# A change to a kernel

A Trainium2 kernel in raw Bass. Each change is traced through the code before it is run; then its result is given, and at the end why.

## The inputs

From the reference program:

~~~python
D_MODEL = 1024
BATCH = 1
SEQ = 512
DEPTH = 2
CHUNK = 64
N_META = 16
N_A_LAYERS = DEPTH // 2
N_B_LAYERS = DEPTH - N_A_LAYERS
S5_GROUP = 16
S5_GROUPS = D_MODEL // S5_GROUP
S5_STATE = 64
S5_MIN_STEP = 1e-3
S5_MAX_STEP = 1e-1
N_HEADS = 16
N_KV_HEADS = 4
HEAD_DIM = 64
GQ = N_HEADS // N_KV_HEADS
WINDOW = 128
WINDOW_CHUNKS = WINDOW // CHUNK
FFN_DIM = 2816
CONV_WIDTH = 3
RMS_EPS = 1e-6
NEG_INF = -1e30
kernel_name = 'yoco_s5_swa_sink_convffn_meta'
_drawn_inputs = setup_inputs
def setup_inputs(seed: int = 0) -> dict:
    key = jax.random.key(seed)
    ks = jax.random.split(key, 24)
    nrm = jax.random.normal
    f32 = jnp.float32
    D, F, G, P, Hc = D_MODEL, FFN_DIM, S5_GROUPS, S5_STATE, S5_GROUP
    qd, kvd = N_HEADS * HEAD_DIM, 2 * N_KV_HEADS * HEAD_DIM
    n_idx = jnp.arange(P, dtype=f32)
    return {
        'x': nrm(ks[0], (BATCH, SEQ, D), f32),
        'meta': nrm(ks[1], (N_META, D), f32),
        's5_norm': 1.0 + 0.02 * nrm(ks[2], (N_A_LAYERS, D), f32),
        's5_lambda_re': -0.5 + 0.01 * nrm(ks[3], (N_A_LAYERS, G, P), f32),
        's5_lambda_im': math.pi * n_idx + 0.01 * nrm(ks[4], (N_A_LAYERS, G, P), f32),
        's5_log_step': jax.random.uniform(ks[5], (N_A_LAYERS, G), f32, math.log(S5_MIN_STEP), math.log(S5_MAX_STEP)),
        's5_b_re': nrm(ks[6], (N_A_LAYERS, G, P, Hc), f32) * (2 * Hc) ** -0.5,
        's5_b_im': nrm(ks[7], (N_A_LAYERS, G, P, Hc), f32) * (2 * Hc) ** -0.5,
        's5_c_re': nrm(ks[8], (N_A_LAYERS, G, Hc, P), f32) * (2 * P) ** -0.5,
        's5_c_im': nrm(ks[9], (N_A_LAYERS, G, Hc, P), f32) * (2 * P) ** -0.5,
        's5_d': nrm(ks[10], (N_A_LAYERS, D), f32),
        's5_w_glu': nrm(ks[11], (N_A_LAYERS, D, 2 * D), f32) * D ** -0.5,
        'kv_norm': 1.0 + 0.02 * nrm(ks[12], (D,), f32),
        'w_kv': nrm(ks[13], (D, kvd), f32) * D ** -0.5,
        'attn_norm': 1.0 + 0.02 * nrm(ks[14], (N_B_LAYERS, D), f32),
        'w_q': nrm(ks[15], (N_B_LAYERS, D, qd), f32) * D ** -0.5,
        'sinks': 0.5 * nrm(ks[16], (N_B_LAYERS, N_HEADS), f32),
        'w_o': nrm(ks[17], (N_B_LAYERS, qd, D), f32) * qd ** -0.5,
        'ffn_norm': 1.0 + 0.02 * nrm(ks[18], (DEPTH, D), f32),
        'ffn_w_up': nrm(ks[19], (DEPTH, D, 2 * F), f32) * D ** -0.5,
        'ffn_conv': nrm(ks[20], (DEPTH, CONV_WIDTH, 2 * F), f32) * CONV_WIDTH ** -0.5,
        'ffn_w_down': nrm(ks[21], (DEPTH, F, D), f32) * F ** -0.5,
        'final_norm': 1.0 + 0.02 * nrm(ks[22], (D,), f32),
    }
def setup_inputs(seed=0):
    import zlib
    import numpy as np
    out = dict(_drawn_inputs(seed))
    spreads = {}
    factors = {'s5_norm': 5.671,
     's5_lambda_re': 8.0,
     's5_b_re': 2.898,
     's5_b_im': 2.92,
     's5_c_re': 2.888,
     's5_c_im': 2.876,
     'kv_norm': 8.0,
     'attn_norm': 8.0,
     'sinks': 4.288,
     'ffn_norm': 2.784,
     'final_norm': 2.825}
    for name, (base, spread) in spreads.items():
        noise = np.random.default_rng([zlib.crc32(name.encode()), seed]).standard_normal(out[name].shape)
        drawn = base * np.exp(spread * noise) if base else spread * noise
        out[name] = __import__('jax').numpy.asarray(drawn.astype(out[name].dtype))
    for name, factor in factors.items():
        out[name] = (out[name] * factor).astype(out[name].dtype)
    return out
~~~

## The kernel

This version passes the check below. Parts that the changes do not touch are left out, as marked.

~~~python
from contextlib import ExitStack
import numpy as np
import concourse.bass as bass
from concourse import mybir
F32 = mybir.dt.float32
F32R = mybir.dt.float32r
I32 = mybir.dt.int32
ACT = mybir.ActivationFunctionType
ALU = mybir.AluOpType
AX = mybir.AxisListType
P = 128
D = 1024
# ... lines 13 to 16 left out
KD = D // P
FFN = 2816
KF = FFN // P
EPS = 1e-6
G, S, HC = 64, 64, 16
T = 8
NC = L // T
PAIRS = G // 2
POOL_MAPS = 6
V_COL = 512 - 7 * (NC - 1)
SP_ROWS = 4
NV = NC - 1
MID_C = NV // 2
TH = T * HC
# ... lines 31 to 50 left out
MAGIC = 1.5 * 2.0 ** 23
TURN = 6.283185
NB = 4
KC = KD // 2
DN = (6, 6, 5, 5)
W_AT = (0, 6, 12, 17)
S_GLU = 0
# ... lines 58 to 79 left out
    def link(self, ins):
        self.did(ins)
        self.sync()
# ... lines 83 to 88 left out
def trunk(nc, x, meta, s5_norm, s5_lambda_re, s5_lambda_im, s5_log_step, s5_b_re, s5_b_im, s5_c_re, s5_c_im,
# ... lines 90 to 96 left out
    class Zone:
        def __init__(self, col, cols):
            self.col, self.end = col, col + cols
        def put(self, name, cols, dtype=F32):
            assert self.col + cols <= self.end, (name, self.col + cols - self.end)
            t = at(name, self.col, cols, dtype)
            self.col += (cols + 7) // 8 * 8
            return t
# ... lines 105 to 110 left out
    Z_B = Z_A + 2 * KD * L
    Z_C = Z_B + 2 * KF * L
# ... lines 113 to 148 left out
    za = Zone(Z_A, 2 * KD * L)
    xc = za.put("xc", T * D)
# ... lines 151 to 153 left out
    zb = Zone(Z_B, 2 * KF * L)
    u5 = zb.put("u5", G * NC)[:].rearrange("p (g c) -> p g c", g=G)
    cpow = [zb.put(f"cpow{r}", PAIRS * (T + 1) * HC)[:].rearrange("p (q k h) -> p q k h", q=PAIRS, k=T + 1)
            for r in range(2)]
    toep = zb.put("toep", G * TH)[:].rearrange("p (g c) -> p g c", g=G)
    zst = zb.put("zst", 3 * 8 * NC)[:].rearrange("p (u r q c) -> p u r q c", u=3, r=2, q=4)
    Z_ZST = zb.col - 3 * 8 * NC
    ltmp = [at(f"ltmp{n}", Z_ZST + 512 * n, 512) for n in range(2)]
    junk = at("junk", Z_B, 2 * D)
    Z_TOEP = Z_B + G * NC + 2 * PAIRS * (T + 1) * HC
    xn = at("xn", Z_TOEP, G * TH)[:].rearrange("p (g t h) -> p g t h", g=G, t=T)
    xt = at("xt", Z_TOEP, 4 * D)
    xt_meta = at("xt_meta", Z_B + G * NC + PAIRS * (T + 1) * HC, D)
    zc = Zone(Z_C, C_COLS)
    phase = zc.put("phase", PAIRS * 3 * NV)[:].rearrange("p (q r c) -> p q r c", q=PAIRS, r=3)
    after = lambda r: phase[:, :, r, MID_C + 1:NV]
    before = lambda r: phase[:, :, r, 0:MID_C][:, :, ::-1]
    zprod = zc.put("zprod", 8 * NV)[:].rearrange("p (r q c) -> p r q c", r=2, q=4)
# ... lines 172 to 174 left out
    turn8 = zc.put("turn8", PAIRS)
    chunk8 = zc.put("chunk8", MID_C)
    ptmp = zc.put("ptmp", 4 * TH)
    ssq5 = zc.put("ssq5", T)
    rst5 = zc.put("rst5", T)
    dgain = zc.put("dgain", KD)
    cg = [t[:].rearrange("p (q h) -> p q h", q=PAIRS)
          for t in (at("cg0", Z_ZST + 1024, 512), at("cg1", Z_C + PAIRS * 3 * NV, 512))]
    zp = Zone(Z_C, PAIRS * 3 * NV)
    pm = {n: zp.put("pm_" + n, PAIRS) for n in ("lr", "li", "step", "ar", "th", "v", "n", "f", "q", "m", "a", "b",
                                                "mag", "s", "c", "d", "cr", "ci")}
    pi = zp.put("pm_int", PAIRS, I32)
    chunk_int = zp.put("chunk_int", MID_C, I32)
    zp = Zone(Z_C + 1024, PAIRS * 3 * NV - 1024)
    lrow = zp.put("lrow", P)
    irow = zp.put("irow", P)
    lst = zp.put("lst", 2)
    g5row = zp.put("g5row", PAIRS * HC)
    pick = zp.put("pick", P)
    zh = Zone(Z_H, KD * L)
    rhot = zh.put("rhot", PAIRS * NV)[:].rearrange("p (q c) -> p q c", q=PAIRS)
    win_t = at("win_t", Z_H + 4 * L, 2 * 2 * 4 * TH)[:].rearrange("p (b r q t h) -> p b r q t h", b=2, r=2, q=4, t=T)
    gy = x_raw.rearrange("p k (n x c) -> p k n x c", n=4, x=2)
    zh = Zone(Z_H, KD * L)
# ... lines 199 to 203 left out
    kern = [at(f"kern{n}", pads(Z_SPL)[n], 2 * TH - HC) for n in range(2)]
    same = at("same", pads(Z_SPL)[0] + 2 * TH - HC, HC)
    skip = at("skip", pads(Z_RAW)[0], KD * HC)[:].rearrange("p (k h) -> p k h", k=KD)
    kern_scratch = nc.dram_tensor("kern_scratch", (8, 8, HC, 2 * TH - HC), F32, kind="Internal").ap()
    gelu_scratch = nc.dram_tensor("gelu_scratch", (8, P, 8, NC), F32, kind="Internal").ap()
# ... lines 209 to 212 left out
    zc = Zone(Z_C, C_COLS)
# ... lines 214 to 222 left out
    zc = Zone(Z_C + 3 * L + 2 * L, 2 * L + 2 * L)
# ... lines 224 to 249 left out
    glu_v = s5_w_glu[0].rearrange("(k p) c -> p k c", p=P)
# ... lines 251 to 254 left out
    with ctx:
        sem = lambda name: ctx.enter_context(nc.semaphore(name))
        slot = [ctx.enter_context(nc.psum_tensor(f"slot{n}", [P, 2, 512], F32)) for n in range(4)]
# ... lines 258 to 264 left out
        act_chain, dve_chain, pool_chain = sem("act_chain"), sem("dve_chain"), sem("pool_chain")
        consts_set, par_in, rows_in, crow_in, b_in, c_in, g5_in = (
            sem(n) for n in ("consts_set", "par_in", "rows_in", "crow_in", "b_in", "c_in", "g5_in"))
        x_in = [sem(f"x_in{n}") for n in range(2)]
        first_full, first_copied = sem("first_full"), sem("first_copied")
        PAR_FULL, GAIN_FULL, C_FULL, ROWS_FULL, B_FULL, CONV_FULL, U_FULL = range(1, 8)
        C_COPIED, ROWS_COPIED, CONV_COPIED, U_COPIED = 2, 3, 4, 5
        angles_ready, sincos_ready, lpow_ready, args_ready, turns_ready, ssq5_ready, rst5_ready, xn_ready = (
            sem(n) for n in ("angles_ready", "sincos_ready", "lpow_ready", "args_ready", "turns_ready", "ssq5_ready",
                             "rst5_ready", "xn_ready"))
        bbar_ready, bpad_zero, bpad_ready, rhot_ready = (
            sem(n) for n in ("bbar_ready", "bpad_zero", "bpad_ready", "rhot_ready"))
# ... lines 277 to 309 left out
        block = ctx.enter_context(nc.Block())
        flat = lambda n: slot[n][:, :, :].rearrange("p a n -> p (a n)")
        PAR = [slot[2][:, 1, n * PAIRS:(n + 1) * PAIRS] for n in range(3)]
# ... lines 313 to 319 stand in the diff
        bank_of, at_bank = {}, 0
        for name in banks:
            if name[0] == "y" and name[-1] == "a" and at_bank % 2:
# ... lines 323 to 329 left out
        v_of = lambda b: flat(b % 2)[:, V_COL:V_COL + 8 * NV]
# ... lines 331 to 351 left out
        def _(sp):
# ... lines 353 to 359 left out
            dma(xc[0:2, :], meta.rearrange("(c t) d -> c (t d)", t=T)).then_inc(x_in[0], 16)
            def input_in(n):
                cols = slice(n * T // 4 * D, (n + 1) * T // 4 * D)
                dma(xc[2:NC, cols], x[0].rearrange("(c t) d -> c (t d)", t=T)[:, cols]).then_inc(x_in[n // 2], 16)
# ... lines 364 to 370 left out
            sp.wait_ge(x_in[1], 32)
# ... lines 372 to 375 left out
            def load(buf, src, nk, split):
                if split is not None:
                    sp.wait_ge(hi_done, split)
                    sp.wait_ge(lo_done, split)
                dma(buffer_of(raw_all, buf, nk).rearrange("p (k c) -> p k c", k=nk), src).then_inc(raw_landed[buf], 16)
            def half(w, n, col):
                return w[:, n * KC:(n + 1) * KC, bass.ds(col, P)]
            for n in range(4):
                load(n, half(glu_v, n % 2, n // 2 * D), KC, None)
# ... lines 385 to 387 left out
            def gelu_in(k):
                sp.wait_ge(gy_out[k % 4], 16 * (k // 4 + 1))
                gelu_rows(sp, k, range(SP_ROWS))
            def stream_in(k):
                dma(xt[:, :].rearrange("p (n d) -> p n d", n=4)[:, :, k * P:(k + 1) * P],
                    x[0].rearrange("(n p) d -> p n d", p=P)[:, :, k * P:(k + 1) * P]).then_inc(x_in[k // 4], 16)
            for b in range(4):
                sp.wait_ge(first_full, U_FULL + b)
                kernel_in(b)
            sp.wait_ge(first_full, U_FULL + 7)
# ... lines 398 to 415 stand in the diff
                    for n in range(4):
                        split = sp.snap(i * 4 + (base + n - 3))
                        load(n, half(w, n % 2, cols[n // 2]), KC, split)
            def down(w, base):
                with sp.Fori(0, KD) as i:
                    col = sp.snap(i * P)
                    for n in range(4):
                        split = sp.snap(i * 4 + (base + n - 3))
                        load(n, w[:, W_AT[n]:W_AT[n] + DN[n], bass.ds(col, P)], DN[n], split)
            def one_stream(w, tiles, base):
                with sp.Fori(0, tiles // 2) as i:
                    cols = [sp.snap(i * (2 * P) + n * P) for n in range(2)]
# ... lines 428 to 434 stand in the diff
            for n in range(4):
                load(n, half(q_v, n % 2, n // 2 * P), KC, S_Q + n - 3)
            for a in range(2):
                sp.wait_ge(kv_evicted, a + 1)
                dma(k_scratch[2 * a:2 * a + 2].rearrange("t d n -> (t d) n"), kvt[:, a, :]).then_inc(k_written, 16)
            def k_load(j, scored):
# ... lines 441 to 443 left out
                for half in range(2):
                    rows = slice(half * CH, (half + 1) * CH)
# ... lines 446 to 449 left out
                    dma(kcur[rows, :, BAND:KEYS],
                        kj[:, None, 0:META].to_broadcast([HD, NQ, META])).then_inc(k_in, 16)
# ... lines 452 to 485 left out
        def _(act):
# ... lines 487 to 502 left out
            def gelu_in(k):
                act.wait_ge(gy_out[k % 4], 16 * (k // 4 + 1))
                gelu_rows(act, k, range(SP_ROWS, 8))
            def kernel_out(b):
                act.wait_ge(kern_ready, b + 1)
                act.dma_start(kern_scratch[b].rearrange("g h c -> (g h) c"), kern[b % 2][:, :]
                              ).then_inc(kern_out[b % 2], 16)
# ... lines 510 to 528 left out
            def sink_rows():
                act.wait_ge(crow_in, 32)
                for half in range(2):
                    part = slice(half * CH, (half + 1) * CH)
                    for other in range(2):
                        run(sink[part, other * HP:(other + 1) * HP],
                            sinkrow[part, :].rearrange("p (a b) -> p a b", b=2)[:, :, half ^ other], ACT.Copy)
            def squares(t):
                if t == 0:
                    act.wait_ge(x_in[0], 48)
                if t == T // 2:
                    act.wait_ge(x_in[1], 32)
# ... lines 541 to 544 left out
            def input_copy(b):
                act.wait_ge(first_full, U_FULL + b)
                run(u5[:, 8 * b:8 * (b + 1), :].rearrange("p (a g) c -> p a (g c)", a=2),
                    slot[b % 2][:, :, 0:4 * NC], ACT.Copy).then_inc(first_copied, 1)
            def input_map(b):
                for r in range(2):
                    name = f"w{b}{'ab'[r]}"
                    bank_wait(act, name)
                    run(win[b][:, r].rearrange("p q s -> p (q s)"), in_bank(name), ACT.Copy).then_inc(win_copied, 1)
            def kernels(b):
                if b == 0:
                    act.wait_ge(consts_set, 4)
                if b >= 2:
                    act.wait_ge(kern_out[b % 2], 16 * (b // 2))
                name = f"g{b}"
                bank_wait(act, name)
                run(kern[b % 2][:, TH - HC:], in_bank(name)[:, 0:TH], ACT.Copy).then_inc(kern_ready, 1)
            def padded_b():
                act.wait_ge(bpad_zero, 1)
                act.wait_ge(bbar_ready, 1)
# ... lines 565 to 568 left out
            def turns(step):
                if step == 0:
                    act.wait_ge(args_ready, 1)
                    run(after(1), after(2), ACT.Sin, scale=-TURN)
                    chain.link(run(after(0), after(2), ACT.Sin, scale=0.5 * TURN))
                elif step == 1:
                    chain.link(run(after(0), after(0), ACT.Square))
                    chain.link(run(after(0), after(0), ACT.Copy, scale=-2.0, bias=1.0))
            def mirror(half):
                q16 = slice(half * PAIRS // 2, (half + 1) * PAIRS // 2)
                run(before(0)[:, q16], after(0)[:, q16], ACT.Copy)
                run(before(1)[:, q16], after(1)[:, q16], ACT.Copy, scale=-1.0)
                run(before(2)[:, q16], after(1)[:, q16], ACT.Copy)
                run(after(2)[:, q16], after(1)[:, q16], ACT.Copy, scale=-1.0).then_inc(turns_ready, 1)
            def decay(first, last):
                run(rhot[:, first:last, 1:NV], rho[:, first:last, None].to_broadcast([P, last - first, NV - 1]), ACT.Copy
                    ).then_inc(rhot_ready, 1)
            def gelu(k):
                for x in range(2):
                    bank_wait(act, f"y{k}{'ab'[x]}")
                ins = run(gy[:, k].rearrange("p n x c -> p x n c"),
                          slot[2][:, :, 0:4 * NC].rearrange("p x (n c) -> p x n c", n=4), ACT.Gelu_apprx_tanh)
# ... lines 591 to 596 left out
            def stream(k):
                act.wait_ge(h_full, k + 1)
                run(h[:, k, 0:META + 2 * P], slot[2 + k % 2][:, 0, 0:META + 2 * P], ACT.Copy)
                run(h[:, k, META + 2 * P:L], slot[2 + k % 2][:, 1, 0:2 * P], ACT.Copy).then_inc(h_copied[k % 2], 1)
            act.wait_ge(consts_set, 1)
# ... lines 602 to 607 stand in the diff
            run(ssq5[0:NC, :], ssq5[0:NC, :], ACT.Sqrt, scale=1.0 / D, bias=eps[0:NC, :]).then_inc(ssq5_ready, 1)
            conv_rows()
            act.wait_ge(rst5_ready, 1)
            for t in range(T):
                run(xn[0:NC, :, t, :], xc[0:NC, t * D:(t + 1) * D].rearrange("c (g h) -> c g h", g=G), ACT.Copy,
                    scale=rst5[0:NC, t:t + 1]).then_inc(xn_ready, 1)
            act.wait_ge(xn_ready, T)
            input_map(0)
# ... lines 616 to 635 stand in the diff
            kernel_out(1)
            input_map(4)
            kernels(2)
            kernel_out(2)
            input_map(5)
# ... lines 641 to 656 stand in the diff
                        if n == 2:
                            act.wait_ge(win_pool, 8 - POOL_MAPS)
                            act.wait_ge(win_dve, POOL_MAPS)
                        run(buffer_of(w_hi_all, n, KC), buffer_of(raw_all, n, KC), ACT.Copy).then_inc(hi_done, 1)
                if b >= 1:
                    gelu_in(b - 1)
                if b >= 3:
                    glu_operand(b - 3)
            gelu_in(7)
            for k in range(5, KD):
                glu_operand(k)
            for k in (0, 2, 4, 6):
                stream(k)
# ... lines 670 to 678 left out
            def rms(p):
                act.wait_ge(stat_full[p], 1)
                run(halves(rinv[:, :]), acc_of(3), ACT.Sqrt, scale=1.0 / D, bias=eps[:, :]).then_inc(stat_read[p], 1)
            def gate(m, par):
                act.wait_ge(slab_used, m * 4 + (S_GLU + 4))
# ... lines 684 to 823 left out
            run(rinv[:, 0:4], slot[3][:, 1, 0:4], ACT.Sqrt, scale=1.0 / D, bias=eps[:, :]).then_inc(fin_rms, 1)
# ... lines 825 to 828 left out
        def _(pe):
# ... lines 830 to 834 left out
            pe.wait_ge(consts_set, 2)
# ... lines 836 to 838 left out
            for t in range(2):
                ins = mm(PAR[2][t * S:(t + 1) * S], lst[0:PAIRS, t:t + 1].to_broadcast([PAIRS, S]),
# ... lines 841 to 865 left out
                ins = tr(ROWS[:, 7 * KD + n * 4 * KF:7 * KD + (n + 1) * 4 * KF], crow[0:4 * KF, n * P:(n + 1) * P],
                         ident[0:4 * KF, 0:4 * KF])
            ins.then_inc(first_full, 1)
# ... lines 869 to 874 stand in the diff
                             xn[0:NC, 8 * b + n].rearrange("c t h -> c (t h)"), ident[0:NC, 0:NC])
                ins.then_inc(first_full, 1)
            def input_map(b):
                pe.wait_ge(*((win_dve, b + 1) if b < POOL_MAPS else (win_pool, b + 1 - POOL_MAPS)))
                if b == 0:
                    pe.wait_ge(first_copied, CONV_COPIED)
                for r in range(2):
                    ps = begin_bank(f"w{b}{'ab'[r]}")
                    for q in range(4):
                        ins = tr(ps[:, q * P:(q + 1) * P], win_t[:, b % 2, r, q].rearrange("p t h -> p (t h)"),
                                 ident[:, :])
                    ins.then_inc(bank_full, 1)
            def additions(b):
                for x in "ab":
                    bank_gone(pe, f"w{b}{x}")
                if b < 2:
                    pe.wait_ge(first_copied, U_COPIED + 7)
                else:
                    pe.wait_ge(z_ready, b - 1)
                for q in range(4):
                    for r in range(2):
                        for t in range(2):
                            col = V_COL + (r * 4 + q) * NV
                            ins = mm(flat(b % 2)[t * S:(t + 1) * S, col:col + NV],
                                     win[b][:, r, q, t * S:(t + 1) * S],
                                     u5[:, 2 * (4 * b + q) + t, 0:NV], start=True, stop=True)
                ins.then_inc(v_full, 1)
            def kernels(b):
                pe.wait_ge(skip_ready, 1)
                pe.wait_ge(bpad_ready, 1)
                pe.wait_ge(cpow_ready, b + 1)
                ps = begin_bank(f"g{b}")
                rows = lambda n: slice(n * 2 * HC, (n + 1) * 2 * HC)
                for r in range(2):
                    for n in range(4):
                        mm(ps[rows(n), 0:TH], bpad[r][:, 4 * b + n].rearrange("p g h -> p (g h)"),
                           cpow[r][:, 4 * b + n, 0:T, :].rearrange("p k h -> p (k h)"), start=r == 0, stop=False)
                for n in range(4):
                    ins = mm(ps[rows(n), 0:HC], ident[:, rows(n)], skip[:, b, :], start=False, stop=True)
                ins.then_inc(bank_full, 1)
            def outputs(k):
                pe.wait_ge(toep_in[k], 16 * T)
                pe.wait_ge(z_ready, k + 1)
                ps = [begin_bank(f"y{k}{x}") for x in "ab"]
                for n in range(4):
                    o = lambda x, rows: ps[x][rows, n * NC:(n + 1) * NC]
                    for x in range(2):
                        g = 8 * k + 2 * n + x
                        for rows in (slice(0, S), slice(S, P)):
                            mm(o(x, rows), toep[:, g, rows], u5[:, g, :], start=True, stop=False)
                    for r in range(2):
                        for x in range(2):
                            part = slice(x * S, (x + 1) * S)
                            w = cpow[r][part, 4 * k + n, 1:T + 1, :].rearrange("p k h -> p (k h)")
                            for rows in (slice(0, S), slice(S, P)):
                                ins = mm(o(x, rows), w[:, rows], zst[part, k % 3, r, n, :], start=False, stop=r == 1)
                            if n == 3 and r == 1:
# ... lines 932 to 937 stand in the diff
                elif k == 1:
                    pe.wait_ge(z_ready, 8)
                else:
                    pe.wait_ge(h_copied[k % 2], k // 2)
                tr(ps[:, 0, 0:META], xt_meta[0:META, k * P:(k + 1) * P], ident[0:META, 0:META])
                for n in range(4):
                    col = (META, META + P, 0, P)[n]
                    ins = tr(ps[:, n // 2, col:col + P], xt[:, n * D + k * P:n * D + (k + 1) * P], ident[:, :])
                ins.then_inc(h_full, 1)
            input_map(0)
            inputs(0)
            inputs(1)
            kernels(0)
            input_map(1)
            inputs(2)
            inputs(3)
            input_map(2)
            inputs(4)
            inputs(5)
            input_map(3)
            inputs(6)
            inputs(7)
            additions(0)
            additions(1)
            kernels(1)
            input_map(4)
            kernels(2)
            input_map(5)
# ... lines 966 to 986 stand in the diff
            def slab(s, chunks, buf, dst, x_hi, x_lo, ready=None, part=None, tokens=ALL_TOKENS, used=(1,) * 4):
                nk = sum(chunks)
                start, stop = part or (0, nk)
                k = 0
                for c, tiles_in_c in enumerate(chunks):
                    for kc in range(tiles_in_c):
                        if start <= k < stop:
# ... lines 994 to 999 left out
                            for n, (w, xx) in enumerate(((hi, x_hi), (hi, x_lo), (lo, x_hi))):
                                for half, (a, b) in enumerate(tokens):
                                    ins = mm(slot[dst][:, half, 0:b - a], w, xx[:, k, a:b],
# ... lines 1003 to 1011 left out
            def statistics(p):
                pe.wait_ge(acc_done[p], KD)
                for half in range(2):
                    ins = mm(slot[3][:, half, 0:HALF], ones[:, :], acc[:, half * HALF:(half + 1) * HALF],
# ... lines 1016 to 1020 left out
            def glu_pair(m, e):
                def column(q, part=None, used=(1, 1)):
                    slab(m * 4 + (S_GLU + 2 * q), (KC, KC), 2 * q, 2 * e + q, xg_hi, xg_lo,
                         ready=glu_ready if isinstance(m, int) and m == 0 and q == 0 else None, part=part, used=used)
                if isinstance(m, int) and m == 0:
                    for q in range(2):
                        pe.wait_ge(z_ready, 7 + q)
                        column(q, (0, KC), ((1, 0), (0, 0))[q])
# ... lines 1029 to 1034 stand in the diff
                        pe.wait_ge(h_copied[q], KD // 2)
                    elif q == 0:
# ... lines 1037 to 1045 stand in the diff
                for e in range(2):
                    glu_pair(pe.snap(i * 2 + e), e)
            def up(p, base, before, slot_free, tokens):
                def tile(m):
# ... lines 1050 to 1231 left out
        def _(dve):
            chain = Chain(dve, dve_chain)
            tt, ts, stt = nc.vector.tensor_tensor, nc.vector.tensor_scalar, nc.vector.scalar_tensor_tensor
# ... lines 1235 to 1262 left out
            for hp in range(HP):
                for half in range(2):
                    for other in range(2):
                        nc.vector.memset(negslope[half * CH:(half + 1) * CH, other * HP + hp:other * HP + hp + 1],
                                         -float(2.0 ** (-8.0 * (2 * hp + (half ^ other) + 1) / HEADS)))
# ... lines 1268 to 1272 left out
            ts(a["lr"], PAR[0], -1e-4, None, ALU.min)
            exp_small(a["step"], PAR[2], a["v"], a["n"], a["f"], a["q"], pi[:, :])
            tt(a["ar"], a["lr"], a["step"], ALU.mult)
            link(tt(a["th"], a["li"], a["step"], ALU.mult))
            ts(a["n"], a["th"], float(1 / (2 * np.pi)), MAGIC, ALU.mult, ALU.add)
            link(ts(a["m"], a["th"], float(8 / (2 * np.pi)), MAGIC, ALU.mult, ALU.add))
            ts(a["n"], a["n"], MAGIC, None, ALU.subtract)
            link(ts(a["m"], a["m"], MAGIC, None, ALU.subtract))
            stt(a["a"], a["n"], -PI2_A, a["th"], ALU.mult, ALU.add)
            link(stt(turn8[:, :], a["m"], -PI2_A / 8, a["th"], ALU.mult, ALU.add))
            for part in (PI2_B, PI2_C):
                stt(a["a"], a["n"], -part, a["a"], ALU.mult, ALU.add)
                link(stt(turn8[:, :], a["m"], -part / 8, turn8[:, :], ALU.mult, ALU.add))
            ts(a["a"], a["a"], -PI_IN, PI_IN, ALU.max, ALU.min).then_inc(angles_ready, 1)
            exp_small(a["mag"], a["ar"], a["v"], a["n"], a["f"], a["q"], pi[:, :])
# ... lines 1288 to 1291 left out
            link(tt(a["d"], a["d"], a["th"], ALU.add))
            lam = [lpow[r][:, 1, :] for r in range(2)]
            dve.wait_ge(sincos_ready, 1)
            tt(lam[0], a["mag"], a["c"], ALU.mult)
            link(tt(lam[1], a["mag"], a["s"], ALU.mult))
            ltmp_of = lambda n: [ltmp[r][:, 0:n * PAIRS].rearrange("p (k q) -> p k q", k=n) for r in range(2)]
# ... lines 1298 to 1305 stand in the diff
            tt(a["a"], lam[1], a["li"], ALU.mult)
            tt(a["ci"], lam[1], a["lr"], ALU.mult)
            link(tt(a["b"], a["n"], a["li"], ALU.mult))
            tt(a["cr"], a["cr"], a["a"], ALU.add)
            link(tt(a["ci"], a["ci"], a["b"], ALU.subtract))
# ... lines 1311 to 1313 left out
            for r in range(2):
                ins = tt(cg[r], coef[r][:, :, None].to_broadcast([P, PAIRS, HC]), GAIN, ALU.mult)
            link(ins)
# ... lines 1317 to 1339 stand in the diff
                lp = [own[0][:, r * T * PAIRS:(r + 1) * T * PAIRS].rearrange("p (k q) -> p k q", k=T)
                      [:, T - 1::-1, 4 * b:4 * b + 4].rearrange("p t q -> p q t")[:, :, :, None]
                      .to_broadcast([P, 4, T, HC]) for r in range(2)]
                bb = [bbar[r][:, 4 * b:4 * b + 4, None, :].to_broadcast([P, 4, T, HC]) for r in range(2)]
                tmp = own[1].rearrange("p (q t h) -> p q t h", q=4, t=T)
                o = [win_t[:, b % 2, r] for r in range(2)]
                tt(o[0], lp[0], bb[0], ALU.mult)
                tt(o[1], lp[0], bb[1], ALU.mult)
                link(tt(tmp, lp[1], bb[1], ALU.mult))
                link(tt(o[0], o[0], tmp, ALU.subtract))
                link(tt(tmp, lp[1], bb[0], ALU.mult))
                tt(o[1], o[1], tmp, ALU.add).then_inc(win_dve, 1)
                dve.wait_ge(win_dve, b + 1)
            def states(b):
# ... lines 1354 to 1360 left out
                v, o = shaped(v_of(b)), shaped(flat(3)[:, 0:8 * NV])
                cos = phase[:, q4, 0, :][:, None].to_broadcast([P, 2, 4, NV])
                sines = lambda planes: phase[:, q4, planes, :].rearrange("p q r c -> p r q c")
                tt(zprod, v, cos, ALU.mult)
                link(tt(o, v[:, ::-1], sines(slice(1, 3)), ALU.mult))
                link(tt(v, zprod, o, ALU.add))
                for r in range(2):
                    ins = nc.vector.tensor_tensor_scan(
                        flat(3)[:, r * 4 * NV:(r + 1) * 4 * NV], rhot[:, q4, :].rearrange("p q c -> p (q c)"),
                        v_of(b)[:, r * 4 * NV:(r + 1) * 4 * NV], 0.0, ALU.mult, ALU.add)
# ... lines 1371 to 1375 left out
                tt(zst[:, b % 3, :, :, 1:NC], zprod, v, ALU.add).then_inc(z_ready, 1)
            def glu_x_low(k):
                dve.wait_ge(glu_x_hi, k + 1)
                tt(xg_lo[:, k, :], x_raw[:, k, :], f32(xg_hi[:, k, :]), ALU.subtract).then_inc(glu_x_lo, 1)
            def stream(k):
# ... lines 1381 to 1389 stand in the diff
            for k in range(KD):
                glu_x_low(k)
            for k in (1, 3, 5, 7):
                stream(k)
            def update(p, m, e, g, last_slab):
# ... lines 1395 to 1397 left out
                tt(hm, product(e), hm, ALU.add).then_inc(h_done[p], 1)
                if g is not None:
                    dve.wait_ge(x_hi_done[p], m + 1)
                    stt(tile_of(xa_lo, m), tile_of(h, m), column(gain(g), m), f32(tile_of(xa_hi, m)),
                        ALU.mult, ALU.subtract).then_inc(x_lo_done[p], 1)
            def inverse_rms(p, scaled=False):
                dve.wait_ge(stat_read[p], 1)
                nc.vector.reciprocal(rinv[:, :], rinv[:, :]).then_inc(rinv_ready[p], 1)
                dve.wait_ge(rinv_ready[p], 1)
                if scaled:
                    ts(rinv8[:, :], rinv[:, :], HD ** -0.5, None, ALU.mult).then_inc(rinv_ready[p], 1)
# ... lines 1409 to 1416 left out
            def up_x_low(m):
                dve.wait_ge(x_hi_done["glu"], m + 1)
                stt(tile_of(xa_lo, m), tile_of(h, m), column(gain(G_FFN[0]), m), f32(tile_of(xa_hi, m)),
                    ALU.mult, ALU.subtract).then_inc(x_lo_done["glu"], 1)
            def glu(m, e):
# ... lines 1422 to 1424 left out
                tt(tile_of(h, m).rearrange("p (c t) -> p c t", t=T), tile_of(h, m).rearrange("p (c t) -> p c t", t=T),
                   sig[:, e, :].rearrange("p (t c) -> p c t", t=T), ALU.add).then_inc(h_done["glu"], 1)
# ... lines 1427 to 1470 left out
            def attention():
                inverse_rms("dn0", scaled=True)
                dve.wait_ge(rinv_ready["dn0"], 2)
                for q in range(4):
                    dve.wait_ge(slab_used, S_KV + 2 * q + 2)
                    tt(halves(kvt[:, q, :]), acc_of(q), halves(rinv[:, :]), ALU.mult).then_inc(kv_evicted, 1)
                    for k in range(2 * q, 2 * q + 2):
                        dve.wait_ge(xq_hi_done, k + 1)
                        stt(xq_lo[:, k, :], h[:, k, :], gain(G_ATT)[:, k:k + 1], f32(xq_hi[:, k, :]),
                            ALU.mult, ALU.subtract).then_inc(xq_lo_done, 1)
# ... lines 1481 to 1491 left out
                def heads(hp, e, ahead):
# ... lines 1493 to 1501 left out
                    def denominators(t):
# ... lines 1503 to 1505 left out
                        nc.vector.reciprocal(rden[:, e, three], rden[:, e, three]).then_inc(rden_ready, 1)
# ... lines 1507 to 1550 left out
            def out_update(m, e):
# ... lines 1552 to 1555 left out
                ts(sig[:, e, :], tile_of(h, m), column(gain(G_FIN), m), None, ALU.mult).then_inc(hg_done, 1)
            loop_2(KD, out_update)
            dve.wait_ge(fin_rms, 1)
            nc.vector.reciprocal(rinv[:, 0:4], rinv[:, 0:4]).then_inc(fin_rinv, 1)
            dve.wait_ge(fin_rinv, 1)
            dve.wait_ge(ot_copied, KD)
            for n in (1, 3):
                ts(otok[:, n, :], otok[:, n, :], rinv[:, n:n + 1], None, ALU.mult).then_inc(scaled_dve, 1)
        @block.gpsimd
        def _(pool):
            chain = Chain(pool, pool_chain)
            link = chain.link
            tt, ts, memset = nc.gpsimd.tensor_tensor, nc.gpsimd.tensor_scalar, nc.gpsimd.memset
# ... lines 1569 to 1572 left out
            memset(eps[:, :], EPS).then_inc(consts_set, 1)
            pool.wait_ge(consts_set, 1)
            nc.gpsimd.tensor_copy(pick[0:2, :].rearrange("p (t s) -> p t s", t=2),
                                  ident[0:2, 0:2, None].to_broadcast([2, 2, S])).then_inc(consts_set, 1)
            link(nc.gpsimd.iota(chunk_int[:, :], pattern=[[T, MID_C]], base=T, channel_multiplier=0))
            nc.gpsimd.tensor_copy(chunk8[:, :], chunk_int[:, :]).then_inc(consts_set, 1)
# ... lines 1579 to 1587 left out
            tt(same[:, :], same[:, :], blocks[:, 7], ALU.add).then_inc(consts_set, 1)
            pool.wait_ge(first_copied, ROWS_COPIED)
            link(tt(dgain[:, :], gains[:, 5 * KD:6 * KD], gains[:, 6 * KD:7 * KD], ALU.mult))
            tt(skip, dgain[:, :, None].to_broadcast([P, KD, HC]), same[:, None, :].to_broadcast([P, KD, HC]), ALU.mult
# ... lines 1592 to 1594 left out
            def output_maps(b):
                q4 = slice(4 * b, 4 * b + 4)
                c0 = [cpow[r][:, q4, 0, None, :].to_broadcast([P, 4, T, HC]) for r in range(2)]
                lp = [lpow[r][:, 1:T + 1, q4].rearrange("p k q -> p q k")[:, :, :, None].to_broadcast([P, 4, T, HC])
                      for r in range(2)]
                o = [cpow[r][:, q4, 1:T + 1, :] for r in range(2)]
                tmp = ptmp[:, :].rearrange("p (q k h) -> p q k h", q=4, k=T)
                tt(o[0], c0[0], lp[0], ALU.mult)
                link(tt(tmp, c0[1], lp[1], ALU.mult))
                tt(o[1], c0[1], lp[0], ALU.mult)
                link(tt(o[0], o[0], tmp, ALU.add))
                link(tt(tmp, c0[0], lp[1], ALU.mult))
                tt(o[1], o[1], tmp, ALU.subtract).then_inc(cpow_ready, 1)
                pool.wait_ge(cpow_ready, b + 1)
            def input_maps(b):
                bank_wait(pool, f"w{b - 2}b")
                lp = [lpow[r][:, T - 1::-1, 4 * b:4 * b + 4].rearrange("p t q -> p q t")[:, :, :, None]
                      .to_broadcast([P, 4, T, HC]) for r in range(2)]
                bb = [bbar[r][:, 4 * b:4 * b + 4, None, :].to_broadcast([P, 4, T, HC]) for r in range(2)]
                o = [win_t[:, b % 2, r] for r in range(2)]
                tmp = ptmp[:, :].rearrange("p (q t h) -> p q t h", q=4, t=T)
                tt(o[0], lp[0], bb[0], ALU.mult)
                link(tt(tmp, lp[1], bb[1], ALU.mult))
                tt(o[1], lp[0], bb[1], ALU.mult)
                link(tt(o[0], o[0], tmp, ALU.subtract))
                link(tt(tmp, lp[1], bb[0], ALU.mult))
                tt(o[1], o[1], tmp, ALU.add).then_inc(win_pool, 1)
# ... lines 1622 to 1632 stand in the diff
                tt(buffer_of(w_lo_all, buf, nk), buffer_of(raw_all, buf, nk), f32(buffer_of(w_hi_all, buf, nk)),
                   ALU.subtract).then_inc(lo_done, 1)
            def add_square(p, m, par):
# ... lines 1636 to 1640 left out
                tt(acc[:, :], acc[:, :], sq[:, par, :], ALU.add).then_inc(acc_done[p], 1)
# ... lines 1642 to 1652 left out
            for b in range(NB):
                low(S_GLU + b, b, KC)
            def glu(m, e, last):
                low(m * 4 + (S_GLU + 4), 0, KC)
# ... lines 1657 to 1662 left out
                for n in range(1, 4):
                    low(m * 4 + (S_GLU + 4 + n), n, KC)
            loop_2(KD, glu)
            add_square("glu", KD - 1, 1)
            def up(p, base, before):
                def act_low(m):
                    pool.wait_ge(act_hi_done[p], m + 1)
                    real = {"up0": 0, "up1": META}[p]
                    tt(tile_of(act_lo, m, real), abuf[:, real:L], f32(tile_of(act_hi, m, real)), ALU.subtract).then_inc(act_lo_done[p], 1)
# ... lines 1672 to 1679 left out
            def distances(half):
# ... lines 1681 to 1689 left out
                pool.wait_ge(dint_set, half + 1)
# ... lines 1691 to 1772 left out
~~~

## The check

Each version is built for the chip and then run in the instruction-level simulator with its race detector on. The run must end, and the outputs must be finite and agree with the reference within bounds. A version can fail by a data race, a semaphore race, a deadlock, NaN or inf, wrong values, a read of memory that it has not written, or a refusal by the build. The simulator fills memory that was never written with NaN and refuses most reads of bytes that still belong to an earlier tile.

## Change 1, to the kernel above

~~~diff
--- before.py
+++ after.py
@@ -313,7 +313,7 @@
         ROWS = slot[2][:, 1, P:512]
         GAIN = slot[2][:, 0, :].rearrange("p (q h) -> p q h", q=PAIRS)
         B_RAW = [slot[3][:, r, :].rearrange("p (h q) -> p q h", q=PAIRS) for r in range(2)]
-        ORDER = "w0 g0 w1 w2 w3 g1 w4 g2 w5 g3 y0 g4 y1 g5 y2 g6 w6 y3 g7 w7 y4 y5 y6 y7"
+        ORDER = "w0 g0 w1 w2 w3 g1 w4 g2 w5 g3 y0 g4 y1 g5 w6 y2 w7 y3 g6 y4 g7 y5 y6 y7"
         banks = []
         for step in ORDER.split():
             banks += [step] if step[0] == "g" else [step + "a", step + "b"]
@@ -398,18 +398,22 @@
             for b in range(4, 8):
                 gelu_in(b - 4)
                 kernel_in(b)
-            for k in range(4, 6):
-                gelu_in(k)
+            gelu_in(4)
             bank_wait(sp, "y3b")
             dma(xt_meta[0:META, :], meta).then_inc(x_in[0], 16)
             stream_in(0)
             stream_in(1)
-            gelu_in(6)
+            gelu_in(5)
             stream_in(2)
             stream_in(3)
+            gelu_in(6)
+            for n in range(2):
+                load(n, half(glu_v, n % 2, P), KC, S_GLU + n + 1)
             gelu_in(7)
             for k in range(4, KD):
                 stream_in(k)
+            for n in range(2, 4):
+                load(n, half(glu_v, n % 2, D + P), KC, S_GLU + n + 1)
             def two_streams(w, start, turns, other, base):
                 with sp.Fori(start, turns) as i:
                     cols = [sp.snap(i * P + c) for c in (0, other)]
@@ -428,7 +432,7 @@
                     for n in range(4):
                         split = sp.snap(i * 4 + (base + n - 3))
                         load(n, half(w, n % 2, cols[n // 2]), KC, split)
-            two_streams(glu_v, 1, KD, D, S_GLU)
+            two_streams(glu_v, 2, KD, D, S_GLU)
             two_streams(up_v[0], 0, KF, FFN, S_UP0)
             down(dn_v[0], S_DN0)
             one_stream(kv_v, 4, S_KV)
@@ -602,6 +606,7 @@
             for t in range(T // 2):
                 squares(t)
             output_factors()
+            turns(0)
             for t in range(T // 2, T):
                 squares(t)
             chain.sync()
@@ -616,20 +621,19 @@
             input_copy(0)
             input_copy(1)
             padded_b()
+            turns(1)
             kernels(0)
             input_map(1)
             kernel_out(0)
             input_copy(2)
             input_copy(3)
-            turns(0)
             input_map(2)
             input_copy(4)
             input_copy(5)
-            turns(1)
+            mirror(0)
             input_map(3)
             input_copy(6)
             input_copy(7)
-            mirror(0)
             act.wait_ge(first_full, B_FULL)
             decay(0, 8)
             kernels(1)
@@ -641,16 +645,19 @@
             kernels(3)
             kernel_out(3)
             decay(8, PAIRS)
-            mirror(1)
-            sink_rows()
             run(ssq5[:, 0:1], eps[:, :], ACT.Gelu_apprx_tanh)
             for b in range(8):
                 gelu(b)
-                if b < 4:
-                    kernels(b + 4)
-                    kernel_out(b + 4)
-                if b in (2, 3):
-                    input_map(b + 4)
+                if b in (0, 1, 3, 4):
+                    n = (4, 5, None, 6, 7)[b]
+                    kernels(n)
+                    kernel_out(n)
+                if b in (1, 2):
+                    input_map(b + 5)
+                if b == 0:
+                    mirror(1)
+                if b == 2:
+                    sink_rows()
                 if b == 4:
                     for n in range(NB):
                         act.wait_ge(raw_landed[n], 16)
@@ -869,6 +876,7 @@
             def inputs(b):
                 if b == 0:
                     pe.wait_ge(xn_ready, T)
+                    pe.wait_ge(bbar_ready, 1)
                 pe.wait_ge(first_copied, U_COPIED + b - 2 if b >= 2 else C_COPIED)
                 for n in range(8):
                     ins = tr(slot[b % 2][:, n // 4, (n % 4) * NC:(n % 4 + 1) * NC],
@@ -932,6 +940,8 @@
                                 ins.then_inc(bank_full, 1)
             def stream(k):
                 ps = slot[2 + k % 2]
+                if k % 4 == 0:
+                    pe.wait_ge(*((x_in[0], 48 + 16 * 5), (x_in[1], 32 + 16 * 4))[k // 4])
                 if k == 0:
                     for x in "ab":
                         bank_gone(pe, f"y7{x}")
@@ -966,21 +976,21 @@
             kernels(3)
             additions(2)
             outputs(0)
+            additions(3)
             kernels(4)
-            additions(3)
             outputs(1)
+            additions(4)
             kernels(5)
-            additions(4)
+            input_map(6)
             outputs(2)
+            additions(5)
+            input_map(7)
+            outputs(3)
+            additions(6)
             kernels(6)
-            input_map(6)
-            additions(5)
-            outputs(3)
-            kernels(7)
-            input_map(7)
-            additions(6)
             outputs(4)
             additions(7)
+            kernels(7)
             outputs(5)
             outputs(6)
             outputs(7)
@@ -1029,6 +1039,9 @@
                     for k in range(KC, KD):
                         for q in range(2):
                             column(q, (k, k + 1), ((0, 2), (0, 1))[q])
+                        if KC < k < KD - 1:
+                            for n in range(2 * (k - KC - 1), 2 * (k - KC)):
+                                stream(n)
                     return
                 for q in range(2):
                     if isinstance(m, int) and m == 1:
@@ -1037,9 +1050,7 @@
                         pe.wait_ge(glu_mul, m - 1)
                     column(q)
             glu_pair(0, 0)
-            for k in range(KD):
-                if k % 4 == 0:
-                    pe.wait_ge(*((x_in[0], 48 + 16 * 5), (x_in[1], 32 + 16 * 4))[k // 4])
+            for k in range(KC, KD):
                 stream(k)
             glu_pair(1, 1)
             with pe.Fori(1, KD // 2) as i:
@@ -1298,8 +1309,16 @@
             for n in (1, 2, 4):
                 cmul([lpow[r][:, n + 1:2 * n + 1, :] for r in range(2)], [lpow[r][:, 1:n + 1, :] for r in range(2)],
                      [lpow[r][:, n:n + 1, :].to_broadcast([P, n, PAIRS]) for r in range(2)], ltmp_of(n))
-            ts(turn8[:, :], turn8[:, :], float(1 / (2 * np.pi)), None, ALU.mult)
+            link(ts(turn8[:, :], turn8[:, :], float(1 / (2 * np.pi)), None, ALU.mult))
             tt(rho[:, :], rho[:, :], rho[:, :], ALU.mult).then_inc(lpow_ready, 1)
+            turns = flat(0)[:, 0:PAIRS * MID_C].rearrange("p (q c) -> p q c", q=PAIRS)
+            dve.wait_ge(consts_set, 3)
+            link(tt(turns, turn8[:, :, None].to_broadcast([P, PAIRS, MID_C]),
+                    chunk8[:, None, :].to_broadcast([P, PAIRS, MID_C]), ALU.mult))
+            link(ts(after(1), turns, MAGIC, None, ALU.add))
+            stt(after(2), after(1), MAGIC, turns, ALU.subtract, ALU.subtract).then_inc(args_ready, 1)
+            nc.vector.memset(phase[:, :, 0, MID_C], 1.0)
+            nc.vector.memset(phase[:, :, 1:3, MID_C], 0.0)
             nc.vector.reciprocal(a["d"], a["d"])
             link(ts(a["n"], lam[0], 1.0, None, ALU.subtract))
             tt(a["cr"], a["n"], a["lr"], ALU.mult)
@@ -1317,23 +1336,13 @@
             dve.wait_ge(first_full, B_FULL)
             dve.wait_ge(first_full, C_FULL)
             cmul([bbar[r][:, :, :] for r in range(2)], cg, B_RAW,
-                 [ltmp[r][:, :].rearrange("p (q h) -> p q h", q=PAIRS) for r in range(2)])
+                 [slot[0][:, r, :].rearrange("p (q h) -> p q h", q=PAIRS) for r in range(2)])
             nc.vector.memset(zst[:, :, :, :, 0:1].rearrange("p u r q c -> p (u r q) c"), 0.0)
             link(nc.vector.memset(rhot[:, :, 0:1], 0.0))
             for r in range(2):
                 ins = copy(own[0][:, r * T * PAIRS:(r + 1) * T * PAIRS], lpow[r][:, 0:T, :].rearrange("p k q -> p (k q)"))
             ins.then_inc(bbar_ready, 1)
             dve.wait_ge(bbar_ready, 1)
-            dve.wait_ge(ssq5_ready, 1)
-            nc.vector.reciprocal(rst5[0:NC, :], ssq5[0:NC, :]).then_inc(rst5_ready, 1)
-            def turn_shares():
-                dve.wait_ge(consts_set, 3)
-                link(tt(after(2), turn8[:, :, None].to_broadcast([P, PAIRS, MID_C]),
-                        chunk8[:, None, :].to_broadcast([P, PAIRS, MID_C]), ALU.mult))
-                link(ts(after(1), after(2), MAGIC, None, ALU.add))
-                stt(after(2), after(1), MAGIC, after(2), ALU.subtract, ALU.subtract).then_inc(args_ready, 1)
-                nc.vector.memset(phase[:, :, 0, MID_C], 1.0)
-                nc.vector.memset(phase[:, :, 1:3, MID_C], 0.0)
             def in_map(b):
                 if b >= 2:
                     bank_wait(dve, f"w{b - 2}b")
@@ -1381,9 +1390,7 @@
                 dve.wait_ge(h_full, k + 1)
                 copy(h[:, k, 0:META + 2 * P], slot[2 + k % 2][:, 0, 0:META + 2 * P])
                 copy(h[:, k, META + 2 * P:L], slot[2 + k % 2][:, 1, 0:2 * P]).then_inc(h_copied[k % 2], 1)
-            in_map(0)
-            turn_shares()
-            for b in range(1, POOL_MAPS):
+            for b in range(POOL_MAPS):
                 in_map(b)
             for b in range(8):
                 states(b)
@@ -1622,11 +1629,11 @@
                 pool.wait_ge(win_pool, b + 1 - POOL_MAPS)
             for b in range(6):
                 output_maps(b)
-            output_maps(6)
             pool.wait_ge(bbar_ready, 1)
             input_maps(6)
+            input_maps(7)
+            output_maps(6)
             output_maps(7)
-            input_maps(7)
             bank_wait(pool, "g7")
             def low(s, buf, nk):
                 pool.wait_ge(hi_done, s + 1)
~~~

### Trace

1. The diff hunk by hunk.
 - ORDER: PSUM bank sequence changes between g5 and y5.
 - SP: gelu_in, stream_in and four extra raw-buffer loads are interleaved. The GLU loop starts at 2.
 - ACT: `turns(0)` moves up to just after `output_factors()`, `turns(1)` after `padded_b()`. The mirrors, sink_rows and later kernels and maps move.
 - PE: `inputs(0)` gains `bbar_ready`. `stream` takes the x_in waits, four streams move into `glu_pair(0, 0)`, and the sequence is reordered.
 - DVE: the turn arithmetic moves before the coefficient arithmetic, with its product in slot 0. The bbar temporaries move to slot 0. The `ssq5_ready` wait and the `rst5` reciprocal are removed, and `turn_shares` is removed.
 - Pool: input_maps(6) and (7) come before output_maps(6) and (7).

2. ORDER against the users. PE's new sequence is g3, y0, g4, y1, g5, w6, y2, w7, y3, g6, y4, g7, y5, y6, y7, the same as the string. ACT issues gelu 0, kernels 4; gelu 1, kernels 5, map 6; gelu 2, map 7; gelu 3, kernels 6; gelu 4, kernels 7. That consumes the banks in the same order. The index `(4, 5, None, 6, 7)[b]` is used only for b in 0, 1, 3, 4. This place closes.

3. SP loads. The first four use splits S_GLU-3+n+4 = S_GLU+n+1 for n=0..3, and the columns P and D+P are the second GLU column. `two_streams(glu_v, 2, ...)` then continues at i=2. No trip is lost or repeated.

4. Streams. PE runs n=0,1 at k=KC+1 and n=2,3 at k=KC+2 (KC=4, KD=8), then 4..7 after the pair. Each of the eight streams is issued once, in order. The wait `k % 4 == 0` fires at 0 and 4, as before. The slots are 2 and 3, while the first GLU columns use slots 0 and 1.

5. Pool order. `input_maps(6)` waits on `bank_wait(pool, "w4b")` and `input_maps(7)` on w5b. PE makes w4 and w5 before needing more than cpow_ready 4, and Pool has already issued maps 0 to 5. `bank_wait(pool, "g7")` stays last. No cycle shows here.

6. The moved DVE turn arithmetic: which bytes does `after` name? With L=528 (meta 16 + seq 512), T=8: NC=66, NV=65, MID_C=32, PAIRS=32. `phase` is the first tensor of `Zone(Z_C, C_COLS)`, so element (q, r, c) is at column Z_C + 195q + 65r + c. `after(r)` is c=33..64.
 The parameter scratch is laid at the same base: `zp = Zone(Z_C, PAIRS * 3 * NV)`, with `pm` names of 32 columns each in order. So lr is 0-31, li 32-63, step 64-95, n 192-223, m 288-319, a 320-351, d 480-511, cr 512-543. The overlay is safe only if phase is written after the pm scratch is dead.

7. Is the scratch dead at the new place? After the stt that increments `args_ready`, the DVE still runs `nc.vector.reciprocal(a["d"], a["d"])`, `link(ts(a["n"], lam[0], 1.0, ...))`, `tt(a["cr"], a["n"], a["lr"], ...)` and `tt(a["a"], lam[1], a["li"], ...)`. It is live.
 - after(1), q=2: 390+65+33..64 = 488..519, inside d and cr. `link(ts(after(1), turns, MAGIC, ...))` overwrites d before its reciprocal.
 - `memset(phase[:, :, 0, MID_C], 1.0)`, q=0: column 32, the first column of li.
 - after(2), q=0: 130+33..64 = 163..194, whose last three columns are n 192..194.
 In the old code the whole block followed the bbar arithmetic, after the last use of pm.

8. Is there also an unordered pair between engines? ACT's `turns(0)` does `act.wait_ge(args_ready, 1)`, then `run(after(1), after(2), ACT.Sin, scale=-TURN)` and a second Sin from after(2) to after(0). The DVE, after its increment of args_ready, writes `a["n"]` over 192..194 with no wait in between. Nothing on the DVE there waits for an ACT read: the next printed waits are on B_FULL and C_FULL, later in the stream. Nothing on ACT waits for those DVE instructions either, because args_ready was raised before them.
 ACT also writes after(0), q=0, columns 33..64, over li while the DVE reads it, and after(1), q=1, 293..324, over the start of `a["a"]`. The engines are independent processors synchronised only by semaphores (the Trainium skill, "Trainium Architecture — The Big Picture"). This is an SBUF data race between ACT and DVE.

9. Does ACT reach `turns(0)`? Its predecessors are the first four squares and output_factors, as before; some of their lines are left out. args_ready comes from the DVE after lpow and consts_set 3, and `chunk8` is Pool's increment. The DVE arithmetic needs nothing that lies after turns(0) in ACT. The racing pair does execute.

10. The slot-0 product. `flat(0)[:, 0:1024]` takes both banks. `inputs(b)` waits C_COPIED for b<2, so slots 0 and 1 may hold the C transposes. The printed DVE wait is only consts_set 3; whether sincos_ready already follows the C copy is in left-out lines. The question stays open. The new `pe.wait_ge(bbar_ready, 1)` does protect the later bbar scratch from inputs(0).

11. The removed reciprocal. ACT still has `.then_inc(ssq5_ready, 1)` and then `act.wait_ge(rst5_ready, 1)`. The sole printed increment, `nc.vector.reciprocal(rst5[0:NC, :], ssq5[0:NC, :]).then_inc(rst5_ready, 1)`, is deleted, and no added line restores it. rst5_ready stays 0, ACT stops before the xn copies, and PE's `pe.wait_ge(xn_ready, T)` never passes. That is a certain hang, provided the run gets that far.

12. Ranking. ACT meets turns(0) before the second half of the squares and well before the rst5_ready wait. The unordered ACT/DVE accesses to phase and pm bytes therefore come first in the run; the hang would follow, and the clobbered d and li would also give wrong values. The forecast is a data race on the Z_C overlay, with the missing rst5 increment as the second candidate if the detector lets the pair by.

Verdict before the run: it fails with a data race (chance of passing: 2 in 100).

### Result

The version failed with a data race.

~~~text
RaceCondition: Single-core race (core 0)
WRITE(phase_87) without proper synchronization with prior op READ(pick_126) which is PE instruction #5, but this WRITE is only synchronized with PE instructions through #4.
Prior Instruction I-2361 :  PE Matmult wait:S[g5_in]>=16 out=[dt.float32@slot2_set:[[1024, 128], [1, 512]]] in=[dt.float32@g5row_125_set:[[512, 2], [1, 512]], dt.float32@pick_126_set:[[128, 2], [1, 128]]] start_tensor_calc=True stop_tensor_calc=True tile_size=(32, 128) tile_position=(0, 0)  update:S[first_full]++1
Current Instruction I-7518 : DVE TensorScalarPtr wait:S[dve_chain]>=49 out=[dt.float32@phase_87_set+98:[[6240, 128], [195, 32], [1, 32]]] in=[dt.float32@slot0_set:[[1024, 128], [1, 1024]], 12582912] op0=AluOpType.add reverse0=False op1=AluOpType.bypass reverse1=False apply_transpose=False is_tensor_scalar_addr=False is_scalar_tensor_tensor=False is_tensor_tensor_scan=False negate_second_output=False  update:S[dve_chain]++1
~~~

## Trying a fix

Steps 6 and 7 saw `phase` written too early over `pm`; the message names another tenant. DVE I-7518, `link(ts(after(1), turns, MAGIC, None, ALU.add))`, is ordered through PE #4; PE #5, the gain matmul, still reads `pick`. `pick` occupies columns 1800-1927 from Z_C; `after(1)` at q=9 covers 1853-1884. The moved block precedes the B_FULL wait. This repair writes `phase` after that wait and the last `pm` read. Directly before the bbar `cmul` supplies both, and slot 0 is still withheld from `inputs(0)` by `bbar_ready`. The last memset needs a link, because `cmul` reuses slot 0. Step 11's deleted `rst5` reciprocal must return as well, since ACT would stop at `rst5_ready`.

~~~diff
--- before.py
+++ after.py
@@ -1312,12 +1312,4 @@
             link(ts(turn8[:, :], turn8[:, :], float(1 / (2 * np.pi)), None, ALU.mult))
             tt(rho[:, :], rho[:, :], rho[:, :], ALU.mult).then_inc(lpow_ready, 1)
-            turns = flat(0)[:, 0:PAIRS * MID_C].rearrange("p (q c) -> p q c", q=PAIRS)
-            dve.wait_ge(consts_set, 3)
-            link(tt(turns, turn8[:, :, None].to_broadcast([P, PAIRS, MID_C]),
-                    chunk8[:, None, :].to_broadcast([P, PAIRS, MID_C]), ALU.mult))
-            link(ts(after(1), turns, MAGIC, None, ALU.add))
-            stt(after(2), after(1), MAGIC, turns, ALU.subtract, ALU.subtract).then_inc(args_ready, 1)
-            nc.vector.memset(phase[:, :, 0, MID_C], 1.0)
-            nc.vector.memset(phase[:, :, 1:3, MID_C], 0.0)
             nc.vector.reciprocal(a["d"], a["d"])
             link(ts(a["n"], lam[0], 1.0, None, ALU.subtract))
@@ -1336,4 +1328,12 @@
             dve.wait_ge(first_full, B_FULL)
             dve.wait_ge(first_full, C_FULL)
+            turns = flat(0)[:, 0:PAIRS * MID_C].rearrange("p (q c) -> p q c", q=PAIRS)
+            dve.wait_ge(consts_set, 3)
+            link(tt(turns, turn8[:, :, None].to_broadcast([P, PAIRS, MID_C]),
+                    chunk8[:, None, :].to_broadcast([P, PAIRS, MID_C]), ALU.mult))
+            link(ts(after(1), turns, MAGIC, None, ALU.add))
+            stt(after(2), after(1), MAGIC, turns, ALU.subtract, ALU.subtract).then_inc(args_ready, 1)
+            nc.vector.memset(phase[:, :, 0, MID_C], 1.0)
+            link(nc.vector.memset(phase[:, :, 1:3, MID_C], 0.0))
             cmul([bbar[r][:, :, :] for r in range(2)], cg, B_RAW,
                  [slot[0][:, r, :].rearrange("p (q h) -> p q h", q=PAIRS) for r in range(2)])
@@ -1344,4 +1344,6 @@
             ins.then_inc(bbar_ready, 1)
             dve.wait_ge(bbar_ready, 1)
+            dve.wait_ge(ssq5_ready, 1)
+            nc.vector.reciprocal(rst5[0:NC, :], ssq5[0:NC, :]).then_inc(rst5_ready, 1)
             def in_map(b):
                 if b >= 2:
~~~

The B_FULL wait covers the PE reads of `pick` and `g5row`, and the linked coefficient products end the use of `pm`. The restored reciprocal releases ACT. ACT now waits in `turns(0)` for DVE work behind B_FULL; a cycle would need PE's B transposes to depend on later ACT work, which is unlikely but rests on left-out lines. A later fault among the reordered kernels and streams may still be hidden. Chance of passing: 66 in 100.

The patched version passed the check.

The run confirms that the moved block and the restored reciprocal pass together; neither was tested alone, nor run on a chip. The patch cures the fault. It gives up the turn arithmetic's place ahead of the coefficients, so ACT's `turns(0)`, and the squares behind it, now wait past B_FULL. "The last memset needs a link" was not shown: no run left it out. Ending the use of `pm` rests partly on left-out lines. The reported pair did not require the `B_FULL` wait itself: a wait for `GAIN_FULL` would also order PE #5, which fills `GAIN` and raises `first_full`, before the write.

## Why change 1 failed

The deciding rule is that overlapping accesses by two engines, at least one of them a write, need a synchronisation between them. It comes from the message, and the Trainium skill's architecture page says engines synchronise only through semaphores. Before the change, `turn_shares` stood behind `dve.wait_ge(first_full, B_FULL)`. A chip would be harmed (not run): the DVE itself overwrites parts of `a["d"]` and `li` before its last reads of them.

The trace in hindsight. The forecast was right about a data race on the overlay of `phase` on scratch at Z_C, but it named another pair. Steps 6 and 7 decided it; their columns recount correctly. Step 6 covered only the `pm` zone and left out the zone at Z_C + 1024.

Step 12 is false: "The unordered ACT/DVE accesses to phase and pm bytes therefore come first in the run". The reported DVE write precedes the `args_ready` increment that releases ACT.

Step 11's missing `rst5_ready` increment is real and would hang (not run); the patched version restores it. Step 10 left slot 0 open because of left-out lines. In the first run the slot-0 product preceded the reported write and raised no error; the patched version keeps it at a later place and passes.

To carry over. When writes to a buffer are hoisted, list every scratch zone laid over its address range, each later zone included, and check that each earlier use of them, read or write, on every engine is ordered before the new place. When a block is removed, look for semaphore increments that went with it.
